# A change to a kernel

A Trainium2 kernel in raw Bass. Each change is traced through the code before it is run; then its result is given, and at the end why.

## The inputs

From the reference program:

~~~python
D_MODEL = 1024
BATCH = 1
SEQ = 256
DEPTH = 2
DEC_BATCH = 8
DEC_SEQ = 4
PAST_LEN = 2048
PAGE_SIZE = 128
N_BRANCH = 4
BRANCH_WIDTH = D_MODEL // N_BRANCH
EPS = 1e-6
GLA_HEADS = 4
GLA_HEAD_K = BRANCH_WIDTH // GLA_HEADS // 2
GLA_HEAD_V = BRANCH_WIDTH // GLA_HEADS
GLA_GATE_RANK = 16
GLA_GATE_TAU = 16.0
GLA_CHUNK = 32
MLA_HEADS = 4
MLA_NOPE_DIM = 64
MLA_ROPE_DIM = 32
MLA_V_DIM = BRANCH_WIDTH // MLA_HEADS
MLA_Q_LORA = 256
MLA_KV_LORA = 128
ROPE_THETA = 10000.0
Q_BLOCK = 128
RWKV_HEADS = 4
RWKV_HEAD = BRANCH_WIDTH // RWKV_HEADS
RWKV_DECAY_LORA = 64
RWKV_A_LORA = 64
RWKV_GATE_LORA = 128
RWKV_LN_EPS = 64e-5
MLSTM_HEADS = 4
MLSTM_HEAD_QK = BRANCH_WIDTH // MLSTM_HEADS
MLSTM_HEAD_V = BRANCH_WIDTH // MLSTM_HEADS
MLSTM_CHUNK = 64
MEM_LEN = 256
CA_HEADS = 4
CA_HEAD_DIM = D_MODEL // CA_HEADS
D_FF = 2816
CONV_W = 3
GLA_SIZES = (GLA_HEADS * GLA_HEAD_K, GLA_HEADS * GLA_HEAD_K, GLA_HEADS * GLA_HEAD_V, GLA_GATE_RANK, GLA_HEADS * GLA_HEAD_V)
~~~

The reference program's inputs, by name, type and shape:

~~~text
x_prompt: float32 [1, 256, 1024]
x_sample: float32 [8, 4, 1024]
mem_prompt: float32 [1, 256, 1024]
cache_ckv: float32 [2, 160, 128, 128]
cache_kpe: float32 [2, 160, 128, 32]
page_table: int32 [8, 16]
cache_mem_k: float32 [2, 8, 256, 4, 256]
cache_mem_v: float32 [2, 8, 256, 4, 256]
state_gla: float32 [2, 8, 4, 32, 64]
state_rwkv: float32 [2, 8, 4, 64, 64]
state_rwkv_shift: float32 [2, 8, 1024]
state_mlstm_c: float32 [2, 8, 4, 64, 64]
state_mlstm_n: float32 [2, 8, 4, 64]
state_mlstm_m: float32 [2, 8, 4]
state_conv: float32 [2, 8, 2, 2816]
norm_pre_mix: float32 [2, 1024]
norm_post_mix: float32 [2, 1024]
norm_pre_ca: float32 [2, 1024]
norm_post_ca: float32 [2, 1024]
norm_pre_ffn: float32 [2, 1024]
norm_post_ffn: float32 [2, 1024]
w_in: float32 [2, 1024, 7352]
gla_w_gate2: float32 [2, 16, 128]
gla_b_gate: float32 [2, 128]
gla_norm: float32 [2, 64]
mla_norm_q: float32 [2, 256]
mla_norm_kv: float32 [2, 128]
mla_w_uq: float32 [2, 256, 384]
mla_w_uk: float32 [2, 4, 128, 64]
mla_w_uv: float32 [2, 4, 128, 64]
rwkv_mu: float32 [2, 1024]
rwkv_w0: float32 [2, 256]
rwkv_w2: float32 [2, 64, 256]
rwkv_a0: float32 [2, 256]
rwkv_a2: float32 [2, 64, 256]
rwkv_g2: float32 [2, 128, 256]
rwkv_k_k: float32 [2, 256]
rwkv_k_a: float32 [2, 256]
rwkv_r_k: float32 [2, 4, 64]
rwkv_ln_w: float32 [2, 256]
rwkv_ln_b: float32 [2, 256]
mlstm_i_bias: float32 [2, 4]
mlstm_f_bias: float32 [2, 4]
mlstm_norm: float32 [2, 256]
w_branch: float32 [2, 4, 256, 1024]
w_out: float32 [2, 1024, 1024]
ca_norm_mem: float32 [2, 1024]
ca_w_q: float32 [2, 1024, 1024]
ca_w_k: float32 [2, 1024, 1024]
ca_w_v: float32 [2, 1024, 1024]
ca_w_o: float32 [2, 1024, 1024]
ffn_w_up: float32 [2, 1024, 5632]
ffn_conv_w: float32 [2, 3, 2816]
ffn_conv_b: float32 [2, 2816]
ffn_w_down: float32 [2, 2816, 1024]
~~~

## The kernel

This version passes the check below. Parts that the changes do not touch are left out, as marked.

~~~python
from contextlib import ExitStack
import numpy as np
import concourse.bass as bass
from concourse import mybir
F32 = mybir.dt.float32
I32 = mybir.dt.int32
ALU = mybir.AluOpType
ACT = mybir.ActivationFunctionType
AX = mybir.AxisListType
P = 128
D = 1024
KD = D // P
L = 2
TP, NB, TS = 256, 8, 4
NS = NB * TS
N = TP + NS
# ... lines 17 to 23 left out
CH = 64
NCH = TP // CH
# ... lines 26 to 75 left out
def plan():
    tiles, at = [], 0
    def add(stage, index, n, reader, hold=False):
        nonlocal at
        tiles.append((stage, index, at, n, reader))
        if not hold:
            at += n
    for j in IN_ORDER[:IN_FIRST]:
        add("in", j, KD, "dve" if j in IN_ORDER[:EARLY] else "act")
    for i in range(3):
        add("in_tok", i, 4 * KD, "act", hold=i < 2)
    for j in IN_ORDER[IN_FIRST:]:
        add("late", j, KD, "act")
    at += (-at) % SLOT
    for stage, d, n in MIXING:
        add(stage, (d, n), *((KD, "act") if stage == "gate" else (2, "dve")))
    for j in range(KD):
        add("mem_k", j, KD, "act")
    for stage in ("mem_v0", "out", "mem_v1", "ca_q", "ca_o"):
        if stage in ("mem_v0", "mem_v1"):
            add(stage, 0, 4 * KD, "act", hold=True)
            add(stage, 1, 4 * KD, "act")
        else:
            for j in range(KD):
                add(stage, j, KD, "dve" if stage == "ca_q" and j < EARLY else "act")
    for stage, j in FFN:
        add(stage, j, KD, "act" if stage == "ffn_a" and j >= 2 else "dve")
    for j in range(KD):
        add("down", j, KF, "act")
# ... lines 105 to 121 left out
BANK = [bank_of(g) for g in range(len(TILES))]
# ... lines 123 to 149 left out
    "mla_scalar": ("mla_sq", "mla_r", "mla_qlc", "mla_done"),
    "mla_vector": ("mla_cq", "mla_norm", "mla_qn", "mla_qs", "mla_own_max"),
    "mlstm_tensor": ("ml_f", "ml_turned", "ml_num", "ml_ds", "ml_mean", "ml_ss"),
    "mlstm_scalar": ("ml_log", "ml_exp", "ml_sq", "ml_r"),
    "mlstm_vector": ("ml_abs", "ml_rows", "ml_gw", "ml_k", "ml_em", "ml_dc", "ml_h", "ml_c", "ml_state", "ml_done"),
    "rwkv_tensor": ("rw_lora", "rw_kks", "rw_gated", "rw_bonus", "rw_ut", "rw_mean", "rw_ss"),
    "rwkv_scalar": ("rw_tw", "rw_sig", "rw_inv", "rw_exp", "rw_tl", "rw_utok", "rw_yc", "rw_sq", "rw_r"),
    "rwkv_vector": ("rw_pm", "rw_kk", "rw_clamped", "rw_cum", "rw_bp", "rw_bo", "rw_vec", "rw_utc", "rw_state", "rw_c", "rw_done"),
}
SERIES = {stage: series for series, stages in STAGES.items() for stage in stages}
TIMES = {series: {"norm_squares": KD, "norm_applied": KD, "norm_gained": KD, "norm_early": KD - 1}.get(series, 1)
         for series in STAGES}
PLACE = {stage: k * TIMES[series] for series, stages in STAGES.items() for k, stage in enumerate(stages)}
EACH = {series: len(stages) * TIMES[series] for series, stages in STAGES.items()}
for _n, _names in (
        (1, "halo first_scaled ca_ot"),
        (5, "gate_made"),
        (2, "ca_max ca_o ca_oc ca_p ca_pn ca_pt ca_ptc ca_s conv_halo mla_max mla_ol mla_olc mla_p mla_pn mla_pt mla_ptc mla_s"),
# ... lines 168 to 174 stand in the diff
        (8, "rw_tm"),
        (11, "rw_off rw_t rw_x rw_xc rw_y"),
        (16, "load_conv load_gla load_m0 load_mat load_mem load_rw load_shift stores_conv"),
        (22, "conv conv_state gelu"),
        (32, "load_ml stores_mem"),
        (48, "stores_rw"),
        (64, "stores"),
        (80, "stores_ml")):
    EACH.update(dict.fromkeys(_names.split(), _n))
EACH.update({"gemm_done": len(TILES), "bank_read_act": READER.count("act"), "bank_read_dve": READER.count("dve")})
EACH.update({f"slot_full{k}": 16 * len(range(k, NSLOT, RING)) for k in range(RING)})
EACH.update({f"ca_full{k}": 16 * len(range(k, 2 * NB, MEM_SLOTS)) for k in range(MEM_SLOTS)})
POOL_PAGES = (0, 0, 0, 12, 8, 8, 8, 8)
EACH.update({f"kv_full{b}": 16 * (PAGES - POOL_PAGES[b]) for b in range(NB)})
EACH.update({f"kv_full_pool{b}": 16 * POOL_PAGES[b] for b in range(NB)})
def program(nc, t_in, t_out):
    with ExitStack() as ctx:
        def sb(name, shape, dt=F32):
            return ctx.enter_context(nc.sbuf_tensor(name, shape, dt))
        sems = {}
        def S(name):
            name = SERIES.get(name, name)
            if name not in sems:
                sems[name] = ctx.enter_context(nc.semaphore(name))
            return sems[name]
        now = [0]
        def at(name, n=1):
            return S(name), n + PLACE.get(name, 0) + now[0] * EACH[SERIES.get(name, name)]
        def before(name, n=1):
# ... lines 204 to 222 left out
        ps = ctx.enter_context(nc.psum_tensor("banks", [P, 8, 512], F32))
# ... lines 224 to 257 left out
        S_BANK = (4, 5, 0, 1)
# ... lines 259 to 351 left out
        r_tok, w0 = carve(w0, 4, 256)
        r_pairs, r_x, r_off = [], [], []
        for i in range(2):
            a, w0 = carve(w0, 6, 4, CH)
            r_pairs.append(a)
            a, w0 = carve(w0, 4, CH)
            r_x.append(a)
            a, w0 = carve(w0, 4, CH)
            r_off.append(a)
        r_bv, w0 = carve(w0, 256)
        r_gt, w0 = carve(w0, 2, P)
        r_u, w0 = carve(w0, 256)
        r_st, w0 = carve(w0, 2, 64)
        r_s0, w0 = carve(w0, 2, NB * 64)
        r_uv = prf[:, 0:1024].rearrange("p (h n) -> p h n", h=2)
        r_tok2, w0 = carve(w0, 4, 256)
        r_bv2, w0 = carve(w0, 256)
        r_gt2, w0 = carve(w0, 2, P)
        assert l_end <= w0
        r_sh, w0 = carve(w0, 8, 1 + NB)
        r_pairs, r_x, r_off = r_pairs + r_pairs[:1], r_x + r_x[:1], r_off + r_off[:1]
        r_tt, r_tm, r_at, r_bt, r_rb, r_rkm = ([a[:, k, :, :] for a in r_pairs] for k in range(6))
        r_tok, r_bv, r_gt = (r_tok, r_tok2, r_tok), (r_bv, r_bv2, r_bv), (r_gt, r_gt2, r_gt)
# ... lines 375 to 382 stand in the diff
            return (4 * i + odd, kind * 2 * CH) if kind < 4 else (2 + odd, 0)
        RW_LEVELS = [(j, i) for j in range(1, 6) for i in range(2)] + [(1, 2)]
        RW_LAST = (8, 9, 10)
        mixed_rows = RE[:, :, :].rearrange("p a b -> p (a b)")[:, 0:KD * N].rearrange("p (a b) -> p a b", a=KD)
        vtf = VT[:, :, :].rearrange("p a b -> p (a b)")
        def gate_place(k):
            if k < 4:
                return (O[:, 4, :], O[:, 5, :], PR[:, MIX1, :], PR[:, SPARE, :])[k]
            return vtf[:, (k - 4) % 5 * N:((k - 4) % 5 + 1) * N]
        c_mem, w0 = carve(0, KD, MEM)
        c_mkt, w0 = carve(w0, KD, MEM)
        c_mv, w0 = carve(w0, 2, D)
        c_rs = c_mv[:, 0, 0:MEM]
        c_kv = []
        for i in range(4):
            a, w0 = carve(w0, 2 * D)
            c_kv.append(a)
        c_kv += [prf[:, i * 2 * D:(i + 1) * 2 * D] for i in range(2)]
# ... lines 401 to 429 left out
        def chunks(ap):
            return ap[:, 0:TP].rearrange("p (c t) -> p c t", t=CH)
# ... lines 432 to 460 left out
        with nc.Block() as block:
            @block.sync
            def _(sp):
# ... lines 464 to 466 left out
                for layer in range(L):
# ... lines 468 to 487 left out
                    second, third = page_numbers(sp, 2, (0, 1, 2)), page_numbers(sp, 3, (3,))
                    sp.wait_ge(*at("gemm_done", slot_done(N_IN - 4)))
                    cache(sp, layer, 2, second)
# ... lines 491 to 511 left out
            def _(pool):
                dma(pool, "load_shift", r_hs[:, :, :], dram(0, "shift"))
                added = 0
                for layer in range(L):
                    now[0] = layer
                    def fold(norm):
                        nonlocal added
                        pool.wait_ge(*at(norm + "_sq", 1))
                        for k in range(1, KD):
                            pool.wait_ge(*at(norm + "_sq", k + 1))
                            ins = nc.gpsimd.tensor_tensor(SQ[:, 0, :], SQ[:, 0, :], SQ[:, k, :], ALU.add)
# ... lines 523 to 572 left out
                    dma(pool, "stores_rw", dram(layer, "rwkv_p", t_out), r_st[:, :, :])
# ... lines 574 to 600 left out
            def _(pe):
                for layer in range(L):
                    now[0] = layer
                    mm = nc.tensor.matmul
                    def add(out, lhs, rhs):
                        return mm(out, lhs, rhs, start=False, stop=True, skip_group_check=True)
                    def put(out, lhs, rhs):
                        return mm(out, lhs, rhs, start=True, stop=True, skip_group_check=True)
# ... lines 609 to 612 left out
                    def fence(ins):
                        fences[0] += 1
                        ins.then_inc(S("rows_free"), 1)
                        pe.wait_ge(*at("rows_free", fences[0]))
# ... lines 617 to 623 left out
                    def fill(blocks):
                        for i in range(filled[0], filled[0] + blocks):
# ... lines 626 to 629 left out
                            last = mm(ps[:, BANK[g], 0:N], block_of(t[2] + k), H[:, k, :], start=k == 0, stop=k == KD - 1)
# ... lines 631 to 633 left out
                    def gemm(g, rhs, lhs=None, width=N, normed=None):
                        stage, _, first, n, _ = TILES[g]
                        bank_free(g)
                        bank = BANK[g]
                        if lhs is None:
                            for k in range(n):
# ... lines 640 to 642 left out
                                last = mm(ps[:, bank, 0:width], block_of(first + k), rhs(k), start=k == 0, stop=k == n - 1)
                        else:
                            for k in range(n // 4):
# ... lines 646 to 649 left out
                                last = mm(ps[0:a.shape[1], bank, :], a, four, start=k == 0, stop=k == n // 4 - 1)
# ... lines 651 to 658 left out
                    def mix(until):
                        for g, t, k in mixture[mixed[0]:until]:
                            d, n = t[1]
                            if k == 0:
                                bank_free(g)
                                if t[0] == "up" and d == 0 and n >= 2:
                                    pe.wait_ge(*at("ml_done" if n == 3 else "rw_done"))
                            slot_here(t[2] + k)
                            last = mm(ps[:, BANK[g], 0:N], block_of(t[2] + k), H[:, k, :] if t[0] == "gate" else O[:, 2 * n + k, :],
                                      start=k == 0, stop=k == t[3] - 1)
                            if k == t[3] - 1:
                                last.then_inc(S("gemm_done"), 1)
                        mixed[0] = until
                    def sum_squares(name, ks=range(KD), sq=SQ, bank=7):
                        for k in ks:
                            pe.wait_ge(*at(name + "_sq", k + 1))
                            last = mm(ps[:, bank, 0:sq.shape[2]], C("ones"), sq[:, k, :], start=k == 0, stop=k == KD - 1)
                            if k == KD - 1:
                                last.then_inc(S(name + "_ss"), 1)
                    def projection(stage, rhs, norm):
# ... lines 679 to 681 left out
                        mm(ps[:, 7, 0:N], C("ones"), SQ[:, 0, :], start=True, stop=False)
                        pe.wait_ge(*at(norm + "_sq", KD))
                        mm(ps[:, 7, 0:N], C("ones"), SQ[:, KD - 1, :], start=False, stop=True).then_inc(S(norm + "_ss"), 1)
                    def early(tiles, norm):
                        for g, t in tiles:
                            bank_free(g)
                        def part(g, t, k):
                            slot_here(t[2] + k)
                            return mm(ps[:, BANK[g], 0:N], block_of(t[2] + k), H[:, k, :], start=k == 0, stop=k == KD - 1)
# ... lines 691 to 718 left out
                    for k in range(KD):
                        slot_here(t[2] + 4 * k)
                        for j in range(4):
                            last = mm(ps[NS * j:NS * j + NS, BANK[g], 0:P], H[:, k, TP:N], block_of(t[2] + 4 * k + j),
# ... lines 723 to 729 left out
                    for i, (c0, n) in enumerate(TT):
                        for h in range(4):
                            r = slice(32 * h, 32 * h + 32)
# ... lines 733 to 736 left out
                    for odd in range(2):
                        b0 = 64 * odd
                        for h in range(4):
                            r = slice(32 * h, 32 * h + 32)
# ... lines 741 to 743 left out
                        if not odd:
                            fence(last)
                    for h in range(4):
                        r = slice(32 * h, 32 * h + 32)
# ... lines 748 to 752 left out
                    o_heads = [(h, slice(32 * h, 32 * h + 32), ps[64 * (h % 2):64 * (h % 2) + 64, h // 2, :]) for h in range(4)]
                    for i, (c0, n) in enumerate(TT):
                        for h, r, out in o_heads:
                            last = mm(out[:, c0:c0 + n], VT[0:n, i, h * 64:(h + 1) * 64], g_att[0:n, i, h * n:(h + 1) * n],
                                      start=i == 0, stop=True, skip_group_check=True)
                    fence(last)
                    for c in range(1, NCH):
                        for h, r, out in o_heads:
                            last = add(out[:, c * CH:(c + 1) * CH], g_st[r, c, :], g_q[r, c * CH:(c + 1) * CH])
                    for b in range(NB):
                        j = TP + b * TS
                        for h, r, out in o_heads:
                            last = add(out[:, j:j + TS], g_s0[r, b, :], g_q[r, j:j + TS])
                    last.then_inc(S("gla_o"), 1)
                    pe.wait_ge(*at("mla_sq"))
                    mm(ps[:, 4, 0:N], C("ones"), m_sq[:, 0, :], start=True, stop=False)
                    mm(ps[:, 4, 0:N], C("ones"), m_sq[:, 1, :], start=False, stop=True)
# ... lines 770 to 776 left out
                    for j in range(4):
                        for k in range(2):
                            last = mm(ps[:, 2 + j, 0:N], M("uq", k * 512 + j * P, k * 512 + (j + 1) * P), m_cqn[:, k, :],
# ... lines 780 to 793 left out
                    for qt in range(2):
                        nk = (qt + 1) * P
                        q = slice(qt * P, (qt + 1) * P)
                        for odd in range(2):
                            if odd:
                                fence(last)
                            two = [(h, slice(32 * h, 32 * h + 32), ps[:, 2 * qt + h // 2, 256 * odd:256 * odd + nk])
                                   for h in (odd, 2 + odd)]
                            for h, r, out in two:
                                put(out, m_ql[:, h, q], m_ck[:, 0:nk])
                            for h, r, out in two:
                                last = add(out, m_qp[r, q], m_kp[r, 0:nk])
                        last.then_inc(S("mla_s"), 1)
                    fill(16)
                    for qt in range(2):
# ... lines 809 to 815 left out
                        for h in range(4):
                            for b in range(qt + 1):
                                last = mm(ps[:, qt, h * P:(h + 1) * P], m_cktok[:, b, :], m_pt[:, b, h, :],
# ... lines 819 to 823 left out
                    for b in range(NB):
                        g, f = b // 2, b % 2
                        add(ps[0:NS, 2, NS * g:NS * g + NS], m_qz[:, g, 32 * f:32 * f + 32], m_ck[:, TP:N])
                    for b in range(NB):
                        g, f = b // 2, b % 2
                        last = add(ps[0:NS, 2, NS * g:NS * g + NS], m_qpz[0:32, g, P * f:P * f + 32], m_kp[0:32, TP:N])
                    last.then_inc(S("mla_own"), 1)
                    def scores(b):
                        g, f = b // 2, b % 2
                        bank = S_BANK[g]
# ... lines 834 to 838 left out
                        out = [ps[32 * j:32 * j + 32, bank, :].rearrange("p (i k) -> p i k", i=4) for j in range(4)]
                        for j in range(4):
                            mm(out[j], m_qz[:, g, 32 * f:32 * f + 32], turned(b, j), start=f == 0, stop=True, skip_group_check=True)
                        for k in range(0, P, 32):
                            for j in range(4):
                                last = add(out[j][:, :, k:k + 32], m_qpz[:, g, P * f + k:P * f + k + 32], rotary(b, j))
# ... lines 845 to 860 left out
                    def values(g):
                        pe.wait_ge(*at("mla_pts", g + 1))
                        put(ps[:, 2, 384:385], C("sum_own", P), m_sums[:, 0:1])
                        add(ps[:, 2, 384:385], C("sum_own", P), m_sums[:, 1:2])
                        for b in (2 * g, 2 * g + 1):
                            c = P + P * (b % 2)
                            for i in range(4):
                                for j in range(4):
                                    r = slice(32 * j, 32 * j + 32)
                                    mm(ps[r, 2, c:c + P], m_pts[:, i, r], latents(b, j)[:, i, :],
                                       start=i == 0 and b % 2 == 0, stop=True, skip_group_check=True)
                            last = add(ps[0:NS, 2, c:c + P], m_pot[:, 0:NS], m_cktok[0:NS, 2, :])
# ... lines 873 to 902 left out
                    mix(3)
                    maxima(2)
                    mix(5)
                    maxima_back(2)
                    mix(6)
# ... lines 908 to 910 left out
                    mix(8)
# ... lines 912 to 914 left out
                    mix(9)
                    outputs(2)
                    mix(12)
                    shares(3)
                    mix(14)
                    values(3)
                    mix(15)
# ... lines 922 to 927 left out
                    mix(16)
# ... lines 929 to 944 left out
                    mix(20)
                    pe.wait_ge(*at("ml_k"))
                    for hp in range(2):
                        if hp:
                            pe.wait_ge(*at("ml_em"))
                        for h in (2 * hp, 2 * hp + 1):
# ... lines 951 to 953 left out
                            add(bias[:, 256:416], ident, C("bias_m", 416)[:, 256:416])
                            add(bias[:, 0:256], sel, l_nm[0:4, 0:TP])
                            add(bias[:, 256:416], sel, l_nm[0:4, P:N]).then_inc(S("ml_b"), 1)
                        if hp:
                            mix(24)
# ... lines 959 to 967 left out
                        mix(22 + 4 * hp)
                    pe.wait_ge(*at("ml_w", 4))
                    halves = [(h, slice(64 * (h % 2), 64 * (h % 2) + 64), h // 2) for h in range(4)]
                    def lhs(den, h, i, n):
                        return C("ones", 64, n) if den else VT[0:n, i, 256 + h * 64:256 + (h + 1) * 64]
                    sums = [(den, h, r, hp, ps[r, 3 * hp if den else 4 + hp, :]) for den in range(2) for h, r, hp in halves]
# ... lines 974 to 977 left out
                    for den, h, r, hp, out in sums:
                        add(out[:, P:TP], lhs(den, h, 1, P), l_w[:, h, 256:384])
                    for den, h, r, hp, out in sums:
                        put(out[:, TP:N], lhs(den, h, 2, NS), l_w[0:NS, h, 384:416])
                    for b in range(NB):
                        for den, h, r, hp, out in sums[:4]:
                            add(out[:, TP + b * TS:TP + (b + 1) * TS], l_c0[r, hp, b * 64:(b + 1) * 64],
                                l_qw[r, hp, b * TS:(b + 1) * TS])
                    for den, h, r, hp, out in sums[4:]:
                        last = add(out[:, TP:N], C("ones", 64, 64, r.start), l_nq[r, hp, :])
                    last.then_inc(S("ml_num"), 1)
                    pe.wait_ge(*at("ml_em"))
                    for h, r, hp in halves:
                        s = slice(64 * hp, 64 * hp + NS)
                        put(ps[r, 1 + hp, :], l_kw[s, 2, h * 64:(h + 1) * 64], l_vb[s, h % 2, :])
                    mix(28)
                    pe.wait_ge(*at("ml_dc"))
                    for i in range(2):
                        for h, r, hp in halves:
                            hc = slice(h * 64, (h + 1) * 64)
                            mm(ps[r, 3, hp * 64:(hp + 1) * 64], l_kw[:, i, hc], VT[:, i, 256 + h * 64:256 + (h + 1) * 64],
                               start=i == 0 and hp == 0, stop=True, skip_group_check=True)
                    for i in range(2):
                        for h, r, hp in halves:
                            add(ps[r, 3, P + hp:P + hp + 1], l_kw[:, i, h * 64:(h + 1) * 64], C("ones", 1))
                    for h, r, hp in halves:
                        last = add(ps[r, 3, 136 + hp * NB:136 + (hp + 1) * NB], l_kw[0:NS, 2, h * 64:(h + 1) * 64],
                                   C("batch", NB, NS))
                    last.then_inc(S("ml_ds"), 1)
                    mix(36)
# ... lines 1008 to 1011 left out
                    mix(46)
# ... lines 1013 to 1016 left out
                    mix(56)
                    pe.wait_ge(*at("rw_tw"))
                    pe.wait_ge(*at("ml_state"))
                    for hp in range(2):
                        c = slice(hp * P, (hp + 1) * P)
# ... lines 1022 to 1029 left out
                    mix(66)
# ... lines 1031 to 1034 left out
                    mix(74)
# ... lines 1036 to 1039 left out
                    mix(82)
                    pe.wait_ge(*at("rw_vec"))
                    def rw_pairs(i):
                        c0, n = TT[i]
                        t = slice(c0, c0 + n)
                        if i == 2:
                            pe.wait_ge(*at("rw_st", 4))
                            pe.wait_ge(*at("rw_uc", 4))
                        m = min(n, CH)
                        if i == 1:
                            pe.wait_ge(*at("rw_tokc", 2))
                        for kind, (a, b) in enumerate(((r_al, r_be), (r_be, r_al), (r_rkd, r_al), (r_be, r_rd), (r_rkd, r_rd))):
                            if kind == 4 and i == 1:
                                pe.wait_ge(*at("rw_pairm", 1))
                            for hp in range(2):
                                for p0 in range(0, n, m):
                                    tc = slice(c0 + p0, c0 + p0 + m)
                                    for h, r, _ in halves[2 * hp:2 * hp + 2]:
                                        j, c = rw_place(i, kind, h % 2)
# ... lines 1059 to 1066 stand in the diff
                                    last = turn(ps[0:n, RW_TOKENS[i][two], c:c + P], src[:, hp, t])
                            last.then_inc(S("rw_tok"), 1)
                    def chunks_of(i):
                        return [slice(0, NS)] if i == 2 else [slice(0, CH), slice(CH, P)]
                    def crossed(s):
                        return slice(CH - s.start, P - s.start)
                    def rw_x(level):
                        for j, i in RW_LEVELS[level:level + 2]:
                            pe.wait_ge(*at("rw_off", level + 1 + i))
                        if level:
                            pe.wait_ge(*at("rw_tm", level))
                        for h in range(4):
                            for s in chunks_of(0):
                                for i, out in ((0, s), (1, crossed(s))):
                                    last = put(ps[out, RW_BANKS[i][0], h * CH:(h + 1) * CH], r_off[i][s, h, :], r_tm[i][s, h, :])
                                    if h == 3 and s.start:
                                        last.then_inc(S("rw_x"), 1)
                    def rw_y(level):
                        j, i = RW_LEVELS[level]
                        pe.wait_ge(*at("rw_xc", level + 1))
                        if level > 1:
                            pe.wait_ge(*at("rw_t", level - 1))
                        for h in range(4):
                            c = slice(h * CH, (h + 1) * CH)
                            for s in chunks_of(i):
                                put(ps[s, RW_BANKS[i][1], c], r_x[i][s, h, :], r_tt[i][s, h, :])
                                last = put(ps[crossed(s), i, c], r_tt[i][s, h, :], r_x[i][s, h, :])
                        last.then_inc(S("rw_y"), 1)
                    def rw_y_last(level):
                        pe.wait_ge(*at("rw_xc", level + 2))
                        pe.wait_ge(*at("rw_t", level))
                        for h in range(4):
                            for s in chunks_of(0):
                                for i, out in ((0, s), (1, crossed(s))):
                                    last = put(ps[out, RW_BANKS[i][1], h * CH:(h + 1) * CH], r_x[i][s, h, :], r_tt[i][s, h, :])
                                    if h == 3 and s.start:
# ... lines 1103 to 1108 stand in the diff
                    def rw_y_samples():
                        pe.wait_ge(*at("rw_xc", 11))
                        for h in range(4):
                            last = put(ps[0:NS, RW_BANKS[2][1], h * NS:(h + 1) * NS], r_x[2][0:NS, h, 0:NS], r_tt[2][0:NS, h, 0:NS])
# ... lines 1113 to 1165 stand in the diff
                            hc = slice(h * 64, (h + 1) * 64)
                            put(ps[r, 1, hp * 64:(hp + 1) * 64], tok[s, 1, hc], r_u[s, hc])
                            last = add(ps[r, 1, hp * 64:(hp + 1) * 64], tok[s, 2, hc], tok[s, 3, hc])
                        for h, r, hp in halves:
                            hc = slice(h * 64, (h + 1) * 64)
                            put(ps[r, 4 + hp, cc], r_u[s, hc], r_rb[i][s, h, :])
                            last = add(ps[r, 4 + hp, cc], tok[s, 3, hc], r_rkm[i][s, h, :])
                        if c:
                            fence(last)
# ... lines 1175 to 1188 stand in the diff
                    pe.wait_ge(*at("rw_bgc", 3))
                    pe.wait_ge(*at("load_rw", 16))
                    for h, r, hp in halves:
                        hc = slice(h * 64, (h + 1) * 64)
                        add(ps[r, 4 + hp, N:N + NS], r_bv[2][0:NS, hc], r_tt[2][0:NS, h, 0:NS])
                    for b in range(NB):
                        if b == 4:
                            mix(160)
                        for h, r, hp in halves:
                            both = ps[r, 4 + hp, TP:N + NS].rearrange("p (k b t) -> p k b t", k=2, b=NB)[:, :, b, :]
                            last = add(both, r_s0[r, hp, b * 64:(b + 1) * 64], r_rg[r, hp, b, :, :])
                    last.then_inc(S("rw_u"), 1)
                    mix(164)
                    pe.wait_ge(*at("rw_uc", 5))
                    for hp in range(2):
                        last = turn(ps[0:NS, 1, hp * P:(hp + 1) * P], r_x[2][:, hp, 0:NS])
                    last.then_inc(S("rw_ut"), 1)
                    mix(168)
                    pe.wait_ge(*at("rw_utc"))
                    for h, r, hp in halves:
                        add(ps[r, 4 + hp, TP:N], r_u[0:NS, h * 64:(h + 1) * 64], r_rb[2][0:NS, h, 0:NS])
                    for h, r, hp in halves:
                        add(ps[r, 4 + hp, TP:N], r_tok[2][0:NS, 3, h * 64:(h + 1) * 64], r_rkm[2][0:NS, h, 0:NS])
                    mix(170)
                    pe.wait_ge(*at("rw_tl"))
                    for h, r, hp in halves:
                        s = slice(64 * hp, 64 * hp + 64)
                        last = put(ps[r, 2 + hp, :], r_tok[2][s, 1, h % 2 * 64:h % 2 * 64 + 64], r_uv[s, h % 2, :])
                    last.then_inc(S("rw_ds"), 1)
                    mix(172)
# ... lines 1219 to 1222 left out
                    mix(176)
# ... lines 1224 to 1227 left out
                    mix(next(i for i, (g, t, k) in enumerate(mixture) if t[:2] == ("up", MIX[MEM_SUMS_AT + 1])))
                    sum_squares("mem", sq=c_mkt, bank=4)
                    mix(len(mixture))
# ... lines 1231 to 1246 left out
                    def mem_scores(g):
                        for b in (2 * g, 2 * g + 1):
                            mem_here(b)
                            k_t = c_kv[b % MEM_SLOTS].rearrange("p (a s) -> p a s", a=KD)
                            for h in range(4):
                                for j in range(2):
                                    last = mm(ps[32 * h:32 * h + 32, 4 + g, b % 2 * MEM:(b % 2 + 1) * MEM], O[:, 2 * h + j, TP:N],
# ... lines 1254 to 1264 left out
                    for qt in range(2):
                        q = slice(qt * P, (qt + 1) * P)
                        for h in range(4):
                            for j in range(2):
                                last = mm(ps[:, 2 * qt + h // 2, h % 2 * MEM:(h % 2 + 1) * MEM], O[:, 2 * h + j, q],
# ... lines 1270 to 1282 left out
                    for qt in range(2):
                        pe.wait_ge(*at("ca_ptc", qt + 1))
                        for h in range(4):
                            for j in range(2):
                                d = 2 * h + j
                                for b in range(2):
                                    last = mm(ps[:, 4 * (1 - qt) + d // 4, d % 4 * P:(d % 4 + 1) * P], c_mv[:, b, d * P:(d + 1) * P],
# ... lines 1290 to 1293 left out
                    for b in range(NB):
# ... lines 1295 to 1298 left out
                        for s in range(2):
                            for h in range(4):
                                r = slice(32 * h, 32 * h + 32)
                                last = mm(ps[r, 2, 0:256], c_pts[:, b, s, r], v_b[:, s, 256 * h:256 * h + 256],
# ... lines 1303 to 1317 left out
            def _(act):
# ... lines 1319 to 1322 left out
                for layer in range(L):
# ... lines 1324 to 1326 left out
                    def copy(out, in_, signal=None):
                        step(A(out, in_, ACT.Copy), signal)
                    def wait(name, n=1):
                        act.wait_ge(*at(name, n))
                    def tile_ready(g):
                        wait("gemm_done", g + 1)
                    def rms(name, rs=RS, bank=7):
                        wait(name + "_ss")
                        step(A(rs, ps[:, bank, 0:rs.shape[1]], ACT.Ln, bias=eps, scale=1.0 / D))
# ... lines 1336 to 1460 left out
                    def gate_out(later=False):
                        k, (g, t) = next(gates)
                        if k >= 4:
                            wait("ml_ds")
                        if k >= 9:
                            wait("bank_read_dve", READ_NO[tiles_of("up")[k - 5][0]])
                        tile_ready(g)
                        step(A(gate_place(k), ps[:, BANK[g], 0:N], ACT.Copy if later else ACT.Sigmoid), "bank_read_act")
                        return gate_place(k)
                    raw_gates = [gate_out(later=True), gate_out(later=True)]
# ... lines 1471 to 1482 left out
                    gate_out()
                    gate_out()
                    tables(LOG_EXP)
                    raw_gates = [gate_out(later=True)]
# ... lines 1487 to 1497 left out
                    gate_out()
# ... lines 1499 to 1502 left out
                    raw_gates = [gate_out(later=True)]
# ... lines 1504 to 1510 left out
                    raw_gates.append(gate_out(later=True))
                    tables(SIGMOID)
                    gates_made(*raw_gates)
                    gate_out()
                    def rw_tokens(i):
                        n = TT[i][1]
                        for k, j in enumerate(RW_TOKENS[i]):
                            wait("rw_tok", 2 * i + k + 1)
                            copy(r_tok[i][0:n, 2 * k:2 * k + 2, :], ps[0:n, j, :].rearrange("p (a b) -> p a b", a=2), "rw_tokc")
                    def rw_level(level):
                        j, i = RW_LEVELS[level]
                        n, m = TT[i][1], min(TT[i][1], CH)
                        wait("rw_x", level + 1)
                        src = ps[:, RW_BANKS[i][0], 0:4 * m].rearrange("p (h s) -> p h s", h=4)
                        if i == 1:
                            copy(r_x[1][0:CH, :, :], src[CH:P])
                            copy(r_x[1][CH:P, :, :], src[0:CH], "rw_xc")
                        else:
                            copy(r_x[i][0:n, :, 0:m], src[0:n], "rw_xc")
                    def rw_bv_gt(i):
# ... lines 1531 to 1557 stand in the diff
                    gate_out()
                    for j in range(1, 4):
# ... lines 1560 to 1572 stand in the diff
                    wait("rw_c")
                    step(A(r_t, r_a, ACT.Square), "rw_sq")
                    tables(LOG_EXP)
                    wait("rw_ss")
                    step(A(r_s, ps[:, 4:6, 0:N], ACT.Ln, bias=eps_r, scale=1.0 / 64))
                    step(A(r_s, r_s, ACT.Exp, scale=-0.5), "rw_r")
                    tables(SIGMOID)
                    for k in range(18, len(MIX)):
                        gate_out()
                        if 0 <= k - MEM_SQUARES_AT < KD // 2:
                            if k == MEM_SQUARES_AT:
                                wait("load_mem", 16)
                            squares("mem", c_mem, c_mem, c_mkt, ks=range(2 * (k - MEM_SQUARES_AT), 2 * (k - MEM_SQUARES_AT) + 2))
                        if k == MEM_SCALED_AT:
                            tables(LOG_EXP)
                            rms("mem", c_rs, 4)
                            tables(SIGMOID)
                    tables(LOG_EXP)
# ... lines 1591 to 1656 left out
            def _(dve):
                step = Steps(dve, "dve_step")
                for layer in range(L):
                    now[0] = layer
                    v = nc.vector
                    def wait(name, n=1):
                        dve.wait_ge(*at(name, n))
# ... lines 1664 to 1672 left out
                    def copy(out, in_, signal=None):
                        step(v.tensor_copy(out, in_), signal)
                    def fill(out, value, signal=None):
                        step(v.memset(out, value), signal)
                    MUL, ADD, SUB, MAX, MIN = ALU.mult, ALU.add, ALU.subtract, ALU.max, ALU.min
# ... lines 1678 to 1717 left out
                    tt(chunks(g_t2), bc(chunks(g_cum)[:, :, CH - 1:CH], [P, NCH, CH]), chunks(g_cum), SUB)
# ... lines 1719 to 1739 left out
                    for c in range(1, NCH):
                        e = (c + 1) * CH - 1
# ... lines 1742 to 1958 left out
                    for hp in range(2):
                        a, b = r_cse[:, hp, :], r_cs[:, hp, :]
                        tt(chunks(a), bc(chunks(b)[:, :, CH - 1:CH], [P, NCH, CH]), chunks(b), SUB)
# ... lines 1962 to 1979 left out
                    def sizes(i):
                        return TT[i][1], min(TT[i][1], CH)
                    def mask(i, name, heads, j=0):
                        n, m = sizes(i)
                        o = CON[name] + j * CH
# ... lines 1985 to 1991 left out
                    def rw_masks(i):
# ... lines 1993 to 2003 left out
                        tt(tile_of(r_tt, i), tile_of(r_at, i), mask(i, "level_c", 4), MUL)
# ... lines 2005 to 2012 left out
                    def rw_turned_adds(level):
                        j, i = RW_LEVELS[level]
                        wait("rw_y", level + 1)
                        for to, of in ((0, CH), (CH, 0)):
                            half = r_tm[i][to:to + CH, :, :]
                            tt(half, half, by_head(ps[of:of + CH, i, 0:4 * CH], CH), ADD, "rw_tm" if to else None)
                    def rw_adds(level):
# ... lines 2020 to 2023 left out
                        if level == 9:
                            for to, of in ((0, CH), (CH, 0)):
                                half = r_tt[i][to:to + CH, :, :]
                                tt(half, half, by_head(src[of:of + CH], m), ADD, "rw_t" if to else None)
                        else:
                            tt(tile_of(r_tt, i), tile_of(r_tt, i), by_head(src[0:n], m), ADD, "rw_t")
# ... lines 2030 to 2046 left out
                    for c in range(NCH):
                        e = (c + 1) * CH - 1
                        wait("rw_ds", c + 1)
                        for hp in range(2):
                            src = ps[:, 1, hp * 64:(hp + 1) * 64]
                            sig = "rw_st" if hp else None
                            if c:
                                stt(r_st[:, hp, :], r_st[:, hp, :], r_dec[:, hp, e:e + 1], src, MUL, ADD, sig)
                            else:
                                copy(r_st[:, hp, :], src, sig)
# ... lines 2057 to 2062 left out
                    wait("rw_tokc", 6)
                    for hp in range(2):
                        spread(r_uv, 64 * hp + NS, r_tok[2][0:NS, 3, hp * P:(hp + 1) * P])
                    up_out()
                    wait("rw_utok")
                    for hp in range(2):
                        spread(r_uv, 64 * hp, r_u[0:NS, hp * P:(hp + 1) * P], "rw_utc" if hp else None)
                    up_out()
                    wait("rw_ds", 5)
# ... lines 2072 to 2091 left out
                    def mem_maxima(g):
                        b2 = slice(2 * g, 2 * g + 2)
# ... lines 2094 to 2096 left out
                    def mem_shares(g):
                        b2 = slice(2 * g, 2 * g + 2)
# ... lines 2099 to 2103 left out
                    def mem_turned(g):
                        b2 = slice(2 * g, 2 * g + 2)
# ... lines 2106 to 2111 left out
                    for qt in range(2):
                        wait("ca_s", qt + 1)
                        q = slice(4 * qt, 4 * qt + 4)
                        step(v.tensor_reduce(c_mx[:, q], ps[:, 2 * qt:2 * qt + 2, :].rearrange("p a (b s) -> p (a b) s", b=2), AX.X, MAX))
                        ts(c_nm[:, q], c_mx[:, q], -SCALE_CA, None, MUL, signal="ca_max")
                    for qt in range(2):
                        wait("ca_p", qt + 1)
                        q = slice(4 * qt, 4 * qt + 4)
# ... lines 2120 to 2174 left out
def constants():
    c = np.zeros((P, NCON), np.float32)
    def put(name, a):
        c[:a.shape[0], CON[name]:CON[name] + a.shape[1]] = a
# ... lines 2179 to 2183 left out
    same, r4, c4 = row // CH == col // CH, row[:NS], col[:, :NS]
# ... lines 2185 to 2187 left out
    tok, key = row % CH, np.arange(CH)[None, :]
# ... lines 2189 to 2208 left out
        at = CON["sel_p"] + h // 2 * P + h % 2 * 64
# ... lines 2210 to 2217 left out
    first = np.r_[np.arange(TP) % CH == 0, np.arange(NS) % TS == 0]
# ... lines 2219 to 2257 left out
def kernel(**inputs):
# ... lines 2259 to 2310 left out
    two = lambda t: np.ascontiguousarray(t.reshape(L, NB, 2, P, 64).transpose(0, 3, 2, 1, 4).reshape(L, P, 2, NB * 64))
    a["rwkv"] = two(i["state_rwkv"].transpose(0, 1, 2, 4, 3))
    a["shift"] = np.ascontiguousarray(i["state_rwkv_shift"].reshape(L, NB, 8, P).transpose(0, 3, 2, 1))
    a["ml_c"] = two(i["state_mlstm_c"])
# ... lines 2315 to 2328 left out
    two = lambda t: t.reshape(L, 2, 64, 2, -1, 64).transpose(0, 4, 3, 1, 2, 5).reshape(L, -1, 4, 64, 64)
# ... lines 2330 to 2332 left out
    mm = tok(o["ml_m_ps"])
    return (y[:TP].reshape(1, TP, D), y[TP:].reshape(NB, TS, D),
# ... lines 2335 to 2339 left out
            two(o["rwkv_p"]).transpose(0, 1, 2, 4, 3), two(o["rwkv_s"]).transpose(0, 1, 2, 4, 3),
            shift[:, :1], shift[:, 1:],
            two(o["ml_c_p"]), two(o["ml_c_s"]),
            rows(o["ml_n_p"].reshape(L, P, 2, 1)), rows(o["ml_n_s"]),
            mm[:, :1], mm[:, 1:], conv[:, :1], conv[:, 1:])
~~~

## The check

Each version is built for the chip and then run in the instruction-level simulator with its race detector on. The run must end, and the outputs must be finite and agree with the reference within bounds. A version can fail by a data race, a semaphore race, a deadlock, NaN or inf, wrong values, a read of memory that it has not written, or a refusal by the build. The simulator fills memory that was never written with NaN and refuses most reads of bytes that still belong to an earlier tile.

## Change 1, to the kernel above

~~~diff
--- before.py
+++ after.py
@@ -168,7 +168,9 @@
         (3, "rw_bg rw_bgc rw_pair rw_pairm"),
         (4, "ca_max_s ca_p_s ca_pn_s ca_pt_s ca_pts ml_b ml_e ml_s ml_w mla_max_s mla_maxt mla_nm mla_ols mla_os mla_ot mla_p_s mla_pt_s "
             "mla_pts mla_top mla_topt rw_st"),
-        (5, "rw_ds rw_u rw_uc"),
+        (4, "rw_u"),
+        (16, "rw_u0"),
+        (5, "rw_ds rw_uc"),
         (6, "rw_tok rw_tokc"),
         (8, "ca_o_s ca_ss_s mixed mla_pv page_scores"),
         (12, "rows_free"),
@@ -375,8 +377,8 @@
         r_rkd, r_rd, r_dec = r_csx, r_cse, r_rh
         r_rg = r_gt[2].rearrange("p a b -> p (a b)")[:, 0:2 * NB * 2 * TS].rearrange("p (h b k t) -> p h b k t", h=2, b=NB, k=2)
         RW_BANKS = ((4, 5), (2, 3), (1, 2))
-        RW_BG = ((4, 5), (2, 3), (0, 1))
-        RW_TOKENS = ((4, 5), (0, 1), (0, 0))
+        RW_BG = ((4, (5, 0)), (2, (3, 1)), (0, (1,)))
+        RW_TOKENS = ((4, 5), (0, 1), (0, 1))
         def rw_place(i, kind, odd):
             if i == 2:
                 return 2 + odd, kind * 2 * NS
@@ -1059,8 +1061,6 @@
                                         last = put(ps[p0:p0 + m, j, c + hp * m:c + (hp + 1) * m], a[r, hp, tc], b[r, hp, tc])
                         last.then_inc(S("rw_pair"), 1)
                         for two, sources in enumerate(((r_al, r_kk), (r_cs, SQ[:, 4:6, :]))):
-                            if i == 2 and two:
-                                pe.wait_ge(*at("rw_tokc", 5))
                             for kind, src in enumerate(sources):
                                 for hp in range(2):
                                     c = kind * 256 + hp * P
@@ -1103,6 +1103,7 @@
                                         last.then_inc(S("rw_y"), 1)
                     def rw_x_samples():
                         pe.wait_ge(*at("rw_off", 11))
+                        pe.wait_ge(*at("rw_tokc", 6))
                         for h in range(4):
                             last = put(ps[0:NS, RW_BANKS[2][0], h * NS:(h + 1) * NS], r_off[2][0:NS, h, 0:NS], r_tm[2][0:NS, h, 0:NS])
                         last.then_inc(S("rw_x"), 1)
@@ -1113,53 +1114,55 @@
                         last.then_inc(S("rw_y"), 1)
                     def rw_bg(i):
                         n, m, (bv, gt) = TT[i][1], min(TT[i][1], CH), RW_BG[i]
-                        for s in chunks_of(i):
-                            if s.start:
-                                fence(last)
-                            for h, r, hp in halves:
+                        for h, r, hp in halves:
+                            for bank, s in zip(gt, chunks_of(i)):
                                 c = hp * n + s.start
-                                last = put(ps[r, gt, c:c + m], r_tok[i][s, 0, h * 64:(h + 1) * 64], r_tt[i][s, h, 0:m])
+                                put(ps[r, bank, c:c + m], r_tok[i][s, 0, h * 64:(h + 1) * 64], r_tt[i][s, h, 0:m])
                         for h in range(4):
                             hc = slice(h * 64, (h + 1) * 64)
                             for s in chunks_of(i):
                                 last = put(ps[s, bv, hc], r_bt[i][s, h, 0:m], r_tok[i][s, 3, hc])
                         last.then_inc(S("rw_bg"), 1)
                     rw_pairs(0)
-                    mix(92)
+                    mix(88)
                     rw_pairs(1)
-                    mix(102)
+                    mix(98)
                     pe.wait_ge(*at("rw_tokc", 4))
                     for level in range(0, 10, 2):
                         rw_x(level)
-                        mix(104 + 2 * level)
+                        mix(100 + 5 * level // 2)
                         if level in RW_LAST:
                             rw_y_last(level)
                         else:
                             rw_y(level)
                             rw_y(level + 1)
-                        mix(106 + 2 * level)
+                        mix(min(103 + 5 * level // 2, 122))
                     pe.wait_ge(*at("rw_t", 10))
                     rw_bg(0)
                     rw_bg(1)
-                    mix(124)
+                    mix(126)
+                    for i in range(2):
+                        pe.wait_ge(*at("rw_bgc", i + 1))
+                        for h in range(4):
+                            for s in chunks_of(i):
+                                put(ps[s, 0, i * 256 + h * 64:i * 256 + (h + 1) * 64], r_tt[i][s, h, :],
+                                    r_bv[i][s, h * 64:(h + 1) * 64]).then_inc(S("rw_u0"), 1)
                     for c in range(NCH):
                         i = c // 2
                         s = slice(64 * (c % 2), 64 * (c % 2) + 64)
                         cc = slice(c * CH, (c + 1) * CH)
-                        pe.wait_ge(*at("rw_bgc", i + 1))
                         if c:
                             pe.wait_ge(*at("rw_st", c))
-                        for h, r, hp in halves:
-                            hc = slice(h * 64, (h + 1) * 64)
-                            last = mm(ps[s, 0, hc], r_tt[i][s, h, :], r_bv[i][s, hc], start=h == 0, stop=c == 0,
-                                      skip_group_check=True)
                         for odd in ((c % 2, 1 - c % 2) if c else ()):
                             if odd != c % 2:
                                 fence(last)
+                            else:
+                                pe.wait_ge(*at("rw_u0", 16))
                             for h, r, hp in halves[odd::2]:
-                                last = add(ps[s, 0, h * 64:(h + 1) * 64], r_gt[i][r, hp, s], r_st[r, hp, :])
-                        last.then_inc(S("rw_u"), 1)
-                        mix(126 + 4 * c)
+                                last = add(ps[s, 0, i * 256 + h * 64:i * 256 + (h + 1) * 64], r_gt[i][r, hp, s], r_st[r, hp, :])
+                        if c:
+                            last.then_inc(S("rw_u"), 1)
+                        mix(128 + 4 * c)
                         pe.wait_ge(*at("rw_uc", c + 1))
                         tok = r_tok[i]
                         for h, r, hp in halves:
@@ -1175,14 +1178,13 @@
                             for h, r, hp in halves:
                                 last = add(ps[r, 4 + hp, cc], r_st[r, hp, :], r_rd[r, hp, cc])
                         last.then_inc(S("rw_ds"), 1)
-                        mix(128 + 4 * c)
+                        mix(130 + 4 * c)
                     rw_pairs(2)
                     mix(148)
                     rw_x_samples()
                     mix(150)
                     rw_y_samples()
                     mix(152)
-                    pe.wait_ge(*at("rw_tokc", 6))
                     pe.wait_ge(*at("rw_t", 11))
                     rw_bg(2)
                     mix(158)
@@ -1531,27 +1533,32 @@
                         n, (bv, gt) = TT[i][1], RW_BG[i]
                         wait("rw_bg", i + 1)
                         copy(r_bv[i][0:n, :], ps[0:n, bv, 0:256])
+                        gt, second = gt[0], gt[-1]
                         if i == 2:
                             for hp in range(2):
                                 copy(r_rg[:, hp, :, 0, :], smp(r_rd[:, hp, :]))
                                 copy(r_rg[:, hp, :, 1, :], per_batch(ps[:, gt, hp * NS:(hp + 1) * NS], TS), "rw_bgc" if hp else None)
                         else:
-                            copy(r_gt[i][:, :, 0:n], ps[:, gt, 0:2 * n].rearrange("p (a b) -> p a b", a=2), "rw_bgc")
+                            for s, bank in zip((slice(0, CH), slice(CH, P)), (gt, second)):
+                                copy(r_gt[i][:, :, s], ps[:, bank, 0:2 * n].rearrange("p (a b) -> p a b", a=2)[:, :, s],
+                                     "rw_bgc" if s.start else None)
                     rw_tokens(0)
-                    gate_out()
                     rw_tokens(1)
                     gate_out()
                     for level in range(10):
                         rw_level(level)
-                        if level == 5:
+                        if level in (1, 5):
                             gate_out()
                     gate_out()
                     rw_bv_gt(0)
                     rw_bv_gt(1)
                     for c in range(NCH):
                         s = slice(64 * (c % 2), 64 * (c % 2) + 64)
-                        wait("rw_u", c + 1)
-                        copy(r_u[s, :], ps[s, 0, 0:256], "rw_uc")
+                        if c:
+                            wait("rw_u", c)
+                        else:
+                            wait("rw_u0", 16)
+                        copy(r_u[s, :], ps[s, 0, c // 2 * 256:c // 2 * 256 + 256], "rw_uc")
                         if c == 2:
                             gate_out()
                     rw_tokens(2)
@@ -1560,13 +1567,13 @@
                         copy(r_tok[2][NS * j:NS * j + NS, 1, 0:P], r_tok[2][0:NS, 1 + j % 2, j // 2 * P:(j // 2 + 1) * P],
                              "rw_tl" if j == 3 else None)
                     rw_level(10)
+                    gate_out()
                     rw_bv_gt(2)
+                    wait("rw_u", 4)
+                    copy(r_x[2][:, 0:2, 0:NS], ps[:, 4:6, N:N + NS], "rw_uc")
                     gate_out()
-                    wait("rw_u", 5)
-                    copy(r_x[2][:, 0:2, 0:NS], ps[:, 4:6, N:N + NS], "rw_uc")
                     wait("rw_ut")
                     copy(r_u[0:NS, :], ps[0:NS, 1, 0:256], "rw_utok")
-                    gate_out()
                     wait("rw_ds", 5)
                     copy(r_a, ps[:, 4:6, 0:N], "rw_yc")
                     gate_out()
~~~

### Trace

1. The hunks in order.
   - Counts: `rw_u` goes from 5 to 4 per layer, `rw_u0` is new with 16, and `rw_ds` and `rw_uc` stay at 5.
   - Banks: `RW_BG` gives the gt product a bank per 64-row chunk: (5, 0), (3, 1), (1,). `RW_TOKENS[2]` becomes (0, 1).
   - `rw_pairs`: the wait on `rw_tokc` 5 goes.
   - `rw_x_samples`: gains a wait on `rw_tokc` 6.
   - `rw_bg`: loses its fence and writes two banks.
   - Mixing: the `mix` numbers move.
   - Tensor chunk loop: a new block of 16 `put`s into bank 0, columns `i * 256 + h * 64`, signals `rw_u0`. The loop loses its own tt·bv product, and `rw_u` is raised only when `c` is nonzero.
   - Later tensor section: the wait on `rw_tokc` 6 before `rw_bg(2)` goes.
   - Scalar side: `rw_bv_gt` copies two halves, `gate_out` calls move, the `r_u` copies wait on `rw_u0` 16 or `rw_u` c, and the sample copy waits on `rw_u` 4.

2. Counts. Do the increments equal the table? `rw_u` rises at c = 1, 2, 3 and once after the sample additions, which is 4. The scalar engine waits for 1, 2, 3 and 4. `rw_u0` rises 2 (i) × 4 (h) × 2 (s) = 16 times, and both waiters ask for 16. `rw_uc` is raised at c = 0..3 and by the sample copy, which is 5. All agree across both layers.

3. `rw_bg` without its fence. For one r, the two chunks take their operands from partitions 0–63 and 64–127, which are different row tiles. The Trainium skill's PSUM page says different row tiles may not access one PSUM bank at the same time. The loop `for bank, s in zip(gt, chunks_of(i))` sends them to banks 5 and 0, or 3 and 1. The bv product goes to bank 4 or 2 with output rows `s` matching operand rows `s`, so its two row tiles lie in different quadrants. The collision closes.

4. Are the newly used banks free? Bank 0 for `rw_bg(0)` earlier held tokens of tile 1, whose copy is covered by `pe.wait_ge(*at("rw_tokc", 4))`. It also held the `rw_y` transposed products, read by `rw_turned_adds`. The wait on `rw_t` 10 comes before `rw_bg`. The vector engine's call order is left out, but the last addition must consume results made after those turned adds. Bank 1 for `rw_bg(1)` is in the same position. The state product in bank 1 of the chunk loop now comes after `rw_bgc` 2, waited for in the new block, so the scalar copy of bank 1 is done.

5. New block and bank 0 reads. `pe.wait_ge(*at("rw_bgc", i + 1))` with i = 0 follows the scalar copy of bank 0's gt half, since the signal rides on the second half (`"rw_bgc" if s.start else None`). The first half reads bank 5 earlier in the same queue, ahead of the signal. `r_bv[0]` is copied before it as well; the helper `step` is left out, so how it chains is not visible, but the passing code signalled after the bv copy in the same manner.

6. Tile 2. Tokens now use banks 0 and 1. Bank 0 was last read by the `r_u` copy of c = 3, covered by `rw_uc` 4. Bank 1 was last read by the vector state update, covered by `rw_st` 4 in `rw_pairs`. So removing the `rw_tokc` 5 wait is justified, because two banks replace a reused one. `rw_x_samples` writes bank 1 after `rw_tokc` 6. `rw_bg(2)` writes banks 0 and 1: tokens are out, and `rw_xc` 11, waited for in `rw_y_samples`, closes bank 1.

7. Written bits in bank 0. `put` is `mm(out, lhs, rhs, start=True, ...)` and `add` uses `start=False`. The PSUM page states that a first matmul clears the bits, not the data, over the whole 2 KiB bank on each quadrant it writes, and that a matmul without it overwrites where the bit is clear. The question is which bits survive 16 starts in one bank.
   - For s = 64:128, the puts in order cover columns 0, 64, 128, 192 (i = 0), then 256, 320, 384, 448 (i = 1), each 64 wide.
   - Each put clears quadrants 2 and 3 of bank 0, then sets its own 64 columns.
   - After the last, only columns 448–511 carry set bits. The same holds for s = 0:64.
   - The data of all eight blocks remains readable.

8. Chunk trips.
   - c = 0: no addition; the scalar engine copies rows 0–63, columns 0–255. Data is intact and right.
   - c = 1: i = 0, rows 64–127, `last = add(ps[s, 0, i * 256 + h * 64:...], r_gt[i][r, hp, s], r_st[r, hp, :])` for h = 0..3, columns 0–255. All those bits are clear, so each addition overwrites tt·bv with gt·state alone.
   - c = 2: rows 0–63, columns 256–511; h = 0, 1, 2 overwrite and only h = 3 (448–511) accumulates.
   - c = 3: the same on rows 64–127.

   The earlier code had `start=h == 0` in the chunk itself. Its heads 1–3 found cleared bits, overwrote and set them, and the additions then accumulated. That protection is gone.

9. Could something between set the bits again? Between the block and c = 1, the tensor engine writes bank 1 and banks 4 and 5 in the chunk body. `mix` writes `BANK[g]`, whose definition is left out; a write to bank 0 there would destroy the data anyway. Vector and scalar writes do not touch the bits. Nothing restores them.

10. Consequence. `r_u` for c = 1..3 lacks its tt·bv part, so the state `ps[r, 1, ...]`, the outputs in banks 4 and 5 and `rwkv_p` are wrong by a main term. Every number stays finite, because each column was written.

11. Gates and mixing. `gate_out` calls keep their count: the one after `rw_tokens(0)` reappears at level 1, and the two near the samples are only moved. The `mix` bounds rise monotonically: 88, 98, 100, 103, 105, 108, 110, 113, 115, 118, 120, `min(123, 122)` = 122, 126, 128, ..., 140, 142, 148. Whether the bank turnover admits these orders depends on lines left out; no printed cycle appears.

12. Weighing. The semaphore counts, the bank hand-overs and the removed fences close. The overwritten partial sums at c = 1 occur on every schedule and raise no error. The forecast is finite but wrong values.

Verdict before the run: it gives wrong values (chance of passing: 6 in 100).

### Result

The version deadlocked.

~~~text
DeadlockException: Deadlock detected!
simulate(): machine quiescent with 41 timeline(s) still parked — deadlock:
  Core 0: PE waits for an instruction of its own.
  Core 0: PE is stuck at I-8051 (Matmult, kernel.py:610): rows_free (Sem172) is 11 and must b
~~~

## Trying a fix

PE waits on `rows_free`, which stands at 11; the message is cut before the wanted value. Each `fence` adds one and waits for `fences[0]` plus the layer's base of 12. The kernel before had 12 fences: one in the gla state products (`gla_ds`), one in gla outputs, two in mla, two in `rw_bg`, six in the chunk loop. Change 1 removes the `rw_bg` pair, so layer 0 ends at 10. Layer 1's first fence makes 11 and likely wants 13, the count presumably restarting per layer. Step 2 missed this table entry. The repair is a count of 10, since the two banks make the fences needless. Separately, steps 7 and 8 hold: sixteen starting `put`s clear each other's bits in bank 0. Only the first write per row half may start.

~~~diff
--- before.py
+++ after.py
@@ -174,5 +174,5 @@
         (6, "rw_tok rw_tokc"),
         (8, "ca_o_s ca_ss_s mixed mla_pv page_scores"),
-        (12, "rows_free"),
+        (10, "rows_free"),
         (8, "rw_tm"),
         (11, "rw_off rw_t rw_x rw_xc rw_y"),
@@ -1146,6 +1146,7 @@
                         for h in range(4):
                             for s in chunks_of(i):
-                                put(ps[s, 0, i * 256 + h * 64:i * 256 + (h + 1) * 64], r_tt[i][s, h, :],
-                                    r_bv[i][s, h * 64:(h + 1) * 64]).then_inc(S("rw_u0"), 1)
+                                mm(ps[s, 0, i * 256 + h * 64:i * 256 + (h + 1) * 64], r_tt[i][s, h, :],
+                                   r_bv[i][s, h * 64:(h + 1) * 64], start=i == 0 and h == 0, stop=True,
+                                   skip_group_check=True).then_inc(S("rw_u0"), 1)
                     for c in range(NCH):
                         i = c // 2
~~~

Layer 1 then starts from 10, and its first fence meets its wait at 11. The first product in each row half clears bank 0's bits; the other seven overwrite and set their columns, so the chunk additions accumulate. Reaching layer 1 suggests that layer 0's semaphore and gate orders can finish. The remaining risk is a left-out user of `rows_free`, or wrong values or a race that shows only at the end. These weigh less than the evidence for both repairs. Chance of passing: 88 in 100.

The patched version passed the check.

The run confirms the patched program in the simulator; it was not run on a chip. The patch cures the stall by correcting a count and adds no wait, so the two-bank layout and the later block stay. The run tested both edits together, so it does not prove the `start=i == 0 and h == 0` edit alone. That the fence count restarts per layer was a guess at left-out lines, but the pass bears it out: without the restart, layer 1's first fence would wait for 11 + 10 with `rows_free` at 11.

## Why change 1 failed

The rule comes from the code. `at` returns `n + PLACE.get(name, 0) + now[0] * EACH[...]`, so for the waits of a later layer to keep their meaning on a semaphore that each layer raises only for its own waits, as `rows_free`, each earlier layer must raise the semaphore exactly as often as the table says. Before the change the two fences that `rw_bg` ran per layer brought `rows_free` to 12. Without them layer 0 leaves it at 10, and layer 1's first fence raises it to 11 and waits for 1 + 12 = 13. In the printed code only PE raises `rows_free`, and its next raise comes after the wait in `fence`, so PE cannot release itself. A chip would hang too, since nothing else supplies the missing increments.

The trace in hindsight. Step 2 is incomplete. The counts that it gives are right, but it recounted only `rw_u`, `rw_u0` and `rw_uc`, from rows that the diff edits, and wrote "All agree across both layers" without touching `(12, "rows_free")`.

Step 3 then noted that `rw_bg` lost its fence, but asked only about bank collisions, although the printed `fence` contains `ins.then_inc(S("rows_free"), 1)`. Step 12's claim that the semaphore counts and the removed fences close is false for the same reason, and its forecast of a run that ends with wrong values was not met. Step 11 speaks only of the gates and the `mix` orders, which the patched version keeps.

Steps 7 to 9 hold: the 16 starts do lose the bits, and the patched version no longer has this. Step 10 overstates it: by step 8, head 3 of c = 2 and c = 3 still accumulates and keeps its tt·bv part. The overwriting happens in layer 0, before the stall, but the run never ended to compare outputs. The deadlock was met first, and no run tested the wrong values alone.

To carry over. When a change removes or adds calls to a helper that raises a semaphore, recount that semaphore per layer against its table entry, even if the diff does not touch the entry. A wait offset by layer index times a count that is too high fails only from the second layer on.
